# A change to a kernel

A Trainium2 kernel in Tile. Each change is traced through the code before it is run; then its result is given, and at the end why.

## The inputs

From the reference program:

~~~python
D_MODEL = 2048
BATCH = 1
SEQ = 256
DEPTH = 2
N_MIXERS = 2
N_A = (DEPTH + 1) // 2
N_B = DEPTH // 2
S5_WIDTH = D_MODEL
S5_GROUP = 16
S5_GROUPS = S5_WIDTH // S5_GROUP
S5_STATE = 64
S5_DT_MIN = 1e-3
S5_DT_MAX = 1e-1
LRU_WIDTH = ((4 * D_MODEL // 3 + 255) // 256) * 256
LRU_BLOCKS = 16
LRU_BLOCK = LRU_WIDTH // LRU_BLOCKS
LRU_C = 8.0
CONV_WIDTH = 4
FFN_HIDDEN = ((8 * D_MODEL // 3 + 255) // 256) * 256
N_MOD = 6
EPS = 1e-6
kernel_name = "adaln_hybrid_s5_rglru_swiglu"
~~~

The reference program's inputs, by name, type and shape:

~~~text
x: float32 [1, 256, 2048]
c: float32 [1, 2048]
norm_g: float32 [2, 2, 2048]
w_ada: float32 [2, 2048, 12288]
b_ada: float32 [2, 12288]
s5_w_in: float32 [1, 2048, 2048]
s5_lam_re: float32 [1, 128, 64]
s5_lam_im: float32 [1, 128, 64]
s5_log_dt: float32 [1, 128]
s5_b_re: float32 [1, 128, 64, 16]
s5_b_im: float32 [1, 128, 64, 16]
s5_c_re: float32 [1, 128, 16, 64]
s5_c_im: float32 [1, 128, 16, 64]
s5_d: float32 [1, 2048]
s5_w_glu: float32 [1, 2048, 4096]
lru_w_in: float32 [1, 2048, 5632]
lru_conv_w: float32 [1, 4, 1, 2816]
lru_conv_b: float32 [1, 2816]
lru_w_rg: float32 [1, 16, 176, 176]
lru_b_rg: float32 [1, 2816]
lru_w_ig: float32 [1, 16, 176, 176]
lru_b_ig: float32 [1, 2816]
lru_lam: float32 [1, 2816]
lru_w_out: float32 [1, 2816, 2048]
ffn_w_gu: float32 [2, 2048, 11264]
ffn_w_down: float32 [2, 5632, 2048]
final_g: float32 [2048]
~~~

## The kernel

This version passes the check below. Parts that the changes do not touch are left out, as marked.

~~~python
import math
from contextlib import ExitStack
import numpy as np
import concourse.bass as bass
import concourse.tile as tile
from concourse import mybir
from concourse._compat import with_exitstack
from concourse.masks import make_identity
F32 = mybir.dt.float32
F32R = mybir.dt.float32r
I32 = mybir.dt.int32
AF = mybir.ActivationFunctionType
ALU = mybir.AluOpType
ADD, SUB, MUL = ALU.add, ALU.subtract, ALU.mult
PSUM = bass.MemoryType.PSUM
P = 128
T = 256
MAGIC = 12582912.0
LOG2E = 1.4426950408889634
LN2_HI = 0.693359375
LN2_LO = -2.12194440e-4
TWO_PI_A = 6.28125
TWO_PI_B = 0.0019350051879882812
TWO_PI_C = 2.0 * math.pi - TWO_PI_A - TWO_PI_B
PI_LIM = 3.1415925
def bc(ap, axis, n):
    ap = ap.unsqueeze(axis)
    shape = list(ap.shape)
    shape[axis] = n
    return ap.to_broadcast(shape)
# ... lines 31 to 54 left out
class S5:
    def __init__(self, nc, const, gen, ps, lam, bcd, ident):
        self.nc, self.const, self.gen, self.ps = nc, const, gen, ps
        self.lam, self.bcd, self.ident = lam, bcd, ident
        self.work = None
        self.gt = {}
        self.bct = {}
    def load(self):
        self.lam_t = self.const.tile([P, 4, 64], F32, name="s5lam")
        self.nc.sync.dma_start(self.lam_t, self.lam)
    def load_bc(self, t):
        if t < 16:
            bct = self.gen.tile([P, 4, 4, 16], F32, tag="bct", bufs=2, name=f"bct{t}")
            (self.nc.scalar if self.work else self.nc.sync).dma_start(bct, self.bcd[t])
            self.bct[t] = bct
    def prep(self, w):
        nc, c = self.nc, self.const
        v, s = nc.vector, nc.scalar
        N = 64
        lr, li, ldt = (self.lam_t[:, i] for i in range(3))
        self.dsk = self.lam_t[:, 3]
        self.ag = c.tile([P, 2, N, 4], F32, name="s5ag")
        self.al = c.tile([P, 3, N, 5], F32, name="s5al")
        self.dec = c.tile([P, N], F32, name="s5dec")
        self.ph = c.tile([P, 2, 2, N, 8], F32, name="s5ph")
        self.gs = c.tile([P, 2, 4, 4, 32], F32, name="s5gs")
        self.ls = [c.tile([P, 2, 4, 5, 32], F32, name=f"s5ls{i}") for i in range(4)]
        self.d0 = [c.tile([P, 4, 64], F32, name=f"s5d0{i}") for i in range(2)]
        self.T = [c.tile([P, 4, 4, 32], F32, name=f"s5T{i}") for i in range(3)]
        self.id4 = c.tile([P, 32], F32, name="s5id")
# ... lines 85 to 93 left out
        def one(nm):
            return w.tile([P, N], F32, tag=nm, name=nm)
        def two(nm):
            return w.tile([P, 2, N], F32, tag=nm, name=nm)
        mm = w.tile([P, 2, N, 4], F32, name="prm")
        nn = w.tile([P, 2, N, 4], F32, name="prn")
# ... lines 100 to 103 left out
            def wide(x):
                if not k:
                    return bc(x, 1, 2)
                return bc(x, 2, k)
# ... lines 108 to 116 left out
        def normalise(a):
            m = mm[:, :, :, 0]
            v.tensor_tensor(m, a, a, MUL)
            v.tensor_tensor(m[:, 0], m[:, 0], m[:, 1], ADD)
            v.tensor_scalar(m[:, 0], m[:, 0], -0.5, 1.5, MUL, ADD)
            v.tensor_tensor(a, a, bc(m[:, 0], 1, 2), MUL)
# ... lines 123 to 136 left out
        s.activation(hs, r, AF.Sin, scale=0.5)
# ... lines 138 to 201 left out
    def gen_gl(self, t):
# ... lines 203 to 208 left out
        B = [bct[:, i] for i in range(2)]
        C = [bct[:, 2 + i] for i in range(2)]
        m = [g.tile([P, 4, 5, 16], F32, tag=f"gm{i}", bufs=1, name=f"gm{i}_{t}") for i in range(2)]
        def prod(out, a, pw, n):
            e.tensor_tensor(out[:, :, 0:n], bc(a, 2, n), bc(pw, 3, 16), MUL)
# ... lines 214 to 219 left out
        for (x, pr, pi, dst, n, op1, pi2, op2) in (
                (C, alr, ali, self.ls[t % 4], 5, SUB, aln, SUB),
                (B, agr[:, :, 0:3], agi[:, :, 0:3], self.gs, 3, SUB, agi[:, :, 0:3], ADD)):
# ... lines 223 to 228 left out
    def gen_p(self, t):
# ... lines 230 to 233 left out
        pt = g.tile([P, 2, 4, 8, 8], F32, tag="pt", bufs=3, name=f"pt{t}")
# ... lines 235 to 237 left out
        for i in range(2):
            if self.work:
                pm = self.work.tile([P, 2, 4, 8, 8], F32, tag="sm", bufs=1, name=f"pm{i}_{t}")
            else:
                pm = g.tile([P, 2, 4, 128], F32, tag="G", bufs=2, name=f"pm{i}_{t}")
# ... lines 243 to 249 left out
    def gen2(self, t):
# ... lines 251 to 256 left out
        def tr(i):
            if i == 0:
                d["G"] = g.tile([P, 2, 4, 128], F32, tag="G", bufs=2, name=f"G{t}")
            pg = self.ps.tile([P, 4, 128], F32, tag="pg", bufs=1, name=f"pg{t}_{i}")
            for r in range(4):
                nc.tensor.transpose(pg[:, r], gs[:, i, r], self.ident)
            nc.scalar.activation(d["G"][:, i], pg, AF.Copy)
        def tt():
            d["tp"] = pt = self.ps.tile([P, 4, 32], F32, tag="pt", bufs=1, name=f"pt{t}")
            for i in range(2):
                for r in range(4):
                    nc.tensor.matmul(pt[32 * r:32 * r + 32], gs[:, i, r, 3], ls[:, i, r, 0:4], start=(i == 0),
                                     stop=(i == 1), tile_position=(0, 32 * r), skip_group_check=True)
            nc.vector.scalar_tensor_tensor(pt[:, 0], self.id4, self.dsk[:, 4 * t:4 * t + 1], pt[:, 0], MUL, ADD)
        def ev(q):
            for r in range(4):
                nc.scalar.activation(T4[32 * q:32 * q + 32, r, q:4], d["tp"][32 * r:32 * r + 32, 0:4 - q], AF.Copy)
        return [lambda: tr(0), tt, lambda: tr(1), lambda: [ev(q) for q in range(4)]]
    def u2(self, t, u):
        nc = self.nc
        U = self.work.tile([P, 4, 64], F32, tag="U2", bufs=3, name=f"U2_{t}")
        for r in range(4):
            for q in range(4):
                nc.scalar.activation(U[32 * q:32 * q + 32, r], u[32 * r:32 * r + 32, 64 * q:64 * q + 64], AF.Copy)
        self.gt[t]["U"] = U
    def states(self, t):
        if t < 0:
            return [lambda: None] * 5
        nc, w = self.nc, self.work
        v = nc.vector
        d = self.gt[t]
        G, U = d["G"], d["U"]
        st = {}
        def mm(i, rr):
            if i == 0 and rr == 0:
                st["pv"] = self.ps.tile([P, 2, 4, 64], F32, tag="pv", bufs=1, name=f"pv{t}")
            for r in (rr, rr + 1):
                nc.tensor.matmul(st["pv"][:, i, r], G[:, i, r], U[:, r], start=True, stop=True)
        def chain():
            pt = d["pt"].rearrange("p i r a b -> p i (r a b)")
            d0 = d["d0"].rearrange("p r n -> p (r n)")
            vv = st["pv"].rearrange("p i r n -> p i (r n)")
            def wt(nm):
                return w.tile([P, 2, T], F32, tag=nm, bufs=1, name=f"{nm}_{t}")
# ... lines 301 to 307 left out
            S = w.tile([P, 2, 4, 64], F32, tag="S", bufs=2, name=f"S_{t}")
# ... lines 309 to 313 left out
            d["S"] = S
        return [lambda i=i, r=r: mm(i, r) for i in range(2) for r in (0, 2)] + [chain]
    def outs(self, t, done):
        if t < 0:
            return [lambda: None] * 5
        nc = self.nc
        d = self.gt[t]
        ls = self.ls[t % 4]
        st = {}
        def out(r):
            U, S, T4 = d["U"], d["S"], d["T"]
            if r == 0:
                st["py"] = self.ps.tile([P, 4, 64], F32, tag="py", bufs=1, name=f"py{t}")
            py = st["py"]
            nc.tensor.matmul(py[:, r], T4[:, r], U[:, r], start=True, stop=False, skip_group_check=True)
            for j in range(2):
                nc.tensor.matmul(py[:, r, 1:64], ls[:, j, r, 1:5], S[:, j, r, 0:63],
                                 start=False, stop=(j == 1), skip_group_check=True)
        def fin(q):
            for r in range(4):
                done(t, r, q, st["py"][32 * q:32 * q + 32, r])
            if q == 3:
                del self.gt[t]
        return [lambda r=r: out(r) for r in range(4)] + [lambda: [fin(q) for q in range(4)]]
class Stream:
    def __init__(self, nc, raw, spl, items, nraw, npiece, cond, condz, ones, raw_mod):
        self.nc, self.raw, self.spl = nc, raw, spl
        self.items, self.nraw, self.npiece = items, nraw, npiece
        self.cond, self.condz, self.ones, self.mod = cond, condz, ones, raw_mod
        self.loaded = 0
        self.done = 0
        self.tiles = {}
        self.pieces = []
        self.live = 0
        self.part = 0
        self.ps = self.ew = None
        self.bank = None
        self.rows = None
        self.late = False
    def load(self, upto):
        while self.loaded < min(upto, len(self.items)):
            kind, ap, n = self.items[self.loaded]
            t = self.raw.tile([P, 2048], F32, tag="raw", name=f"raw{self.loaded}")
            nk = n if kind == "w" else 16
            self.nc.sync.dma_start(t[:, 0:nk * P], ap)
            self.tiles[self.loaded] = t
            self.loaded += 1
    def step(self):
        nc = self.nc
        i = self.done
        self.load(i + self.nraw)
        kind, _, n = self.items[i]
        t = self.tiles[i]
        if kind != "w":
            getattr(self, "ada_" + kind)(t, n)
            self.done += 1
            return
        h = (n + 1) // 2
        a, b = ((0, h), (h, n))[self.part]
        k = b - a
        wh = self.spl.tile([P, 8, P], F32R, tag="wh", name=f"wh{i}_{a}")
        wl = self.spl.tile([P, 8, P], F32R, tag="wl", name=f"wl{i}_{a}")
        src = t[:, a * P:b * P]
        dh = wh[:, 0:k].rearrange("p k m -> p (k m)")
        nc.scalar.activation(dh, src, AF.Copy)
        nc.vector.tensor_tensor(wl[:, 0:k].rearrange("p k m -> p (k m)"), src, dh.bitcast(F32), SUB)
        for j in range(k):
            self.pieces.append((wh[:, j], wl[:, j], j == k - 1))
        self.live += 1
        self.part += 1
        if self.part == 2:
            self.part = 0
            self.done += 1
    def ada_a(self, t, n):
        self.nc.vector.tensor_tensor_reduce(t, t, self.cond, 1.0, 0.0, MUL, ADD, self.mod[:, n:n + 1])
    def ada_p(self, t, n):
        nc = self.nc
        q = n % 4
        if q == 0:
            self.bank = self.ps.tile([P, 512], F32, tag="pa", bufs=1, name=f"pa{n}")
        for c in range(4):
            nc.tensor.matmul(self.bank[32 * c:32 * c + 32], self.condz[:, 4 * q + c], t[:, 512 * c:512 * c + 512],
                             start=(q == 0), stop=(q == 3), tile_position=(0, 32 * c), skip_group_check=True)
        if q == 1:
            self.rows_out()
        if q == 3:
            rows = self.ew.tile([P, 512], F32, tag="par", bufs=1, name=f"par{n}")
            nc.scalar.activation(rows, self.bank, AF.Copy)
            self.rows = (rows, n)
    ada_q = ada_p
    def cols(self, dst, src):
        if self.late:
            self.nc.vector.tensor_copy(dst, src)
        else:
            self.nc.scalar.activation(dst, src, AF.Copy)
    def rows_out(self):
        if self.rows:
            nc, (rows, n) = self.nc, self.rows
            pc = self.ps.tile([P, 4], F32, tag="pc", bufs=1, name=f"pc{n}")
            for j in range(4):
                nc.tensor.matmul(pc[:, j:j + 1], rows[:, j * P:j * P + P], self.ones[:, 0:1], start=True, stop=True)
            self.cols(self.mod[:, n - 3:n + 1], pc)
            self.rows = None
    def fill(self, n):
        while n and self.done < len(self.items) and self.items[self.done][0] == "q":
            self.step()
            n -= 1
    def upto(self, n):
        while self.done < n:
            self.step()
    def ahead(self, n=1000):
        while n and self.done < len(self.items):
            kind = self.items[self.done][0]
            if kind == "q" or kind == "w" and self.live >= self.npiece:
                return
            self.step()
            n -= 1
    def next(self):
        if not self.pieces:
            self.ahead()
        self.cur = self.pieces.pop(0)
        return self.cur[0], self.cur[1]
    def used(self):
        if self.cur[2]:
            self.live -= 1
            self.ahead()
    def take(self, n):
        while len(self.pieces) < n:
            self.step()
        out, self.pieces = self.pieces[:n], self.pieces[n:]
        return out
    def free(self, n):
        self.live -= n
        self.ahead()
class Model:
    def __init__(self, ctx, tc, d, out):
        self.ctx, self.tc, self.nc, self.d, self.out = ctx, tc, tc.nc, d, out
        self.side = []
    def pump(self, n=1):
        while self.side and n:
            try:
                next(self.side[0])
                n -= 1
            except StopIteration:
                self.side.pop(0)
    def mac(self, bank, w, x, first, last):
        mm = self.nc.tensor.matmul
        wh, wl = w
        if first:
            mm(bank, wh, x, start=True, stop=False, skip_group_check=True)
            mm(bank[:, 0], wl, x[:, 0], start=False, stop=False, skip_group_check=True)
        else:
            mm(bank[:, 0], wl, x[:, 0], start=False, stop=False, skip_group_check=True)
            mm(bank, wh, x, start=False, stop=last, skip_group_check=True)
    def product(self, ps, rhs, nk, name):
        bank = self.bank(ps, name)
        for k in range(nk):
            self.mac(bank, self.st.next(), rhs(k), k == 0, k == nk - 1)
            self.st.used()
        return bank
    def product2(self, banks, rhs, nk=16, n=16, after={}, lead=0):
        w = [[], []]
        for k in range(nk + lead):
            if k < nk and k % n == 0:
                t = self.st.take(2 * n)
                w[0] += t[:n]
                w[1] += t[n:]
            for i, j in ((0, k), (1, k - lead)):
                if 0 <= j < nk:
                    self.mac(banks[i], w[i][j][0:2], rhs(j), j == 0, j == nk - 1)
                    if w[i][j][2]:
                        self.st.free(1)
            for f in after.get(k, ()):
                f()
    def bank(self, ps, name):
        return ps.tile([P, 2, T], F32, tag="mm", name=name)
    def halves(self, pool, bank, dst, name):
        nc = self.nc
        lo = pool.tile([P, T], F32, tag="evlo", bufs=2, name=f"lo_{name}")
        nc.scalar.activation(lo, bank[:, 1], AF.Copy)
        nc.vector.tensor_tensor(dst, bank[:, 0], lo, ADD)
    def split(self, dst, src):
        self.nc.scalar.activation(dst[:, 0], src, AF.Copy)
        self.nc.vector.tensor_tensor(dst[:, 1], src, dst[:, 0].bitcast(F32), SUB)
    def mods(self, layer, which):
        b = layer * 96 + which * 16
        m = self.mod[:, b:b + 16]
        self.nc.vector.tensor_tensor(m, self.modr[:, b:b + 16], self.bada[:, b:b + 16], ADD)
        return m
    def scale(self, layer, which):
        sc = self.mods(layer, 3 * which + 1)
        self.sh = self.mods(layer, 3 * which)
        self.gsc = self.gscs[:, layer, which]
        self.nc.vector.scalar_tensor_tensor(self.gsc, sc, 1.0, self.ng[:, 2 * layer + which], ADD, MUL)
    def sq_add(self, k, e=None):
        nc = self.nc
        e = e or nc.vector
        if k == 0:
            nc.scalar.activation(self.acc, self.X[:, k], AF.Square)
            return
        sq = self.sqp.tile([P, T], F32, tag="sq", bufs=2, name=f"sq{k}")
        nc.scalar.activation(sq, self.X[:, k], AF.Square)
        if k < 15:
            e.tensor_tensor(self.acc, self.acc, sq, ADD)
        self.sq = sq
    def norm_stat(self, ps, name):
        nc = self.nc
        var = self.sqp.tile([P, 2], F32, tag="var", bufs=1, name=f"var_{name}")
        rs = self.sqp.tile([P, 2], F32, tag="rs", bufs=1, name=f"rs_{name}")
        bank = self.bank(ps, f"nrm_{name}")
        for h in range(2):
            nc.tensor.matmul(bank[:, 0, h:h + 1], self.acc[:, h * P:h * P + P], self.ones[:, 0:1],
                             start=(h == 0), stop=False, skip_group_check=True)
        yield
        for h in range(2):
            nc.tensor.matmul(bank[:, 0, h:h + 1], self.sq[:, h * P:h * P + P], self.ones[:, 0:1],
                             start=False, stop=(h == 1), skip_group_check=True)
        nc.vector.tensor_scalar(var, bank[:, 0, 0:2], 1.0 / 2048.0, 1e-6, MUL, ADD)
        nc.gpsimd.tensor_tensor(rs, var, self.mhalf, ALU.pow)
        yield
        bank = self.bank(ps, f"nrb_{name}")
        for h in range(2):
            nc.tensor.matmul(bank[:, 0, h * P:h * P + P], rs[:, h:h + 1].to_broadcast([P, P]), self.ident,
                             start=True, stop=True)
        self.rs = bank[:, 0]
    def norm_apply(self, rs, name):
        nc, st = self.nc, self.st
        ts = {}
        def scaled(k):
            ts[k] = self.ew.tile([P, T], F32, tag="nt1", bufs=4, name=f"nt{name}_{k}")
            nc.scalar.activation(ts[k], self.X[:, k], AF.Copy, scale=self.gsc[:, k:k + 1])
        rsb = self.ew.tile([P, T], F32, tag="rsb", bufs=1, name=f"rsb_{name}")
        for k in (1, 3, 5):
            scaled(k)
        nc.scalar.activation(rsb, rs, AF.Copy)
        def norm(k):
            if k >= 16:
                return
            if k % 2:
                nc.gpsimd.tensor_tensor(ts[k], ts[k], rsb, MUL)
            else:
                ts[k] = self.ew.tile([P, T], F32, tag="nt0", bufs=2, name=f"nt{name}_{k}")
                nc.vector.scalar_tensor_tensor(ts[k], self.X[:, k], self.gsc[:, k:k + 1], rs, MUL, MUL)
            nc.scalar.activation(self.H[:, k, 0], ts[k], AF.Identity, bias=self.sh[:, k:k + 1])
        def low(k):
            nc.vector.scalar_tensor_tensor(self.H[:, k, 1], ts[k], self.sh[:, k:k + 1],
                                           self.H[:, k, 0].bitcast(F32), ADD, SUB)
        norm(0)
        norm(1)
        norm(2)
        scaled(7)
        for k in range(0, 16, 2):
            low(k)
            norm(k + 3)
            norm(k + 4)
            low(k + 1)
            if k + 9 < 16:
                scaled(k + 9)
            if k == 4:
                st.fill(4)
    def modulate(self, ps, name):
        st = self.st
        stat = self.norm_stat(ps, name)
        next(stat)
        st.fill(1)
        next(stat)
        st.fill(1)
        next(stat, None)
        st.fill(1)
        self.norm_apply(self.rs, name)
        banks = [self.bank(ps, f"{name}_first{i}") for i in range(2)]
        self.product2(banks, self.rhs_h)
        st.rows_out()
        return banks
    def rhs_h(self, k):
        return self.H[:, k]
    def ffn(self, layer, perm, nxt):
        nc, tc = self.nc, self.tc
        with ExitStack() as c:
            hp = c.enter_context(tc.tile_pool(name=f"ffn{layer}", bufs=1))
# ... lines 594 to 596 left out
            hid = hp.tile([P, 22, 2, T], F32R, name=f"hid{layer}")
            for half in range(2):
                for j in range(22):
                    nm = f"{layer}_{half}_{j}"
                    if j == 0 and half == 0:
                        bg, bu = first
                    else:
                        bg = self.product(ps, self.rhs_h, 16, f"g{nm}")
                        bu = self.product(ps, self.rhs_h, 16, f"u{nm}")
                    g = hp.tile([P, T], F32, tag="g", bufs=2, name=f"gs{nm}")
                    u = hp.tile([P, T], F32, tag="u", bufs=2, name=f"us{nm}")
                    self.halves(hp, bg, g, f"g{nm}")
                    nc.scalar.activation(g, g, AF.Silu)
                    self.halves(hp, bu, u, f"u{nm}")
                    nc.vector.tensor_tensor(u, g, u, MUL)
                    self.split(hid[:, j], u)
                    self.pump()
                if half == 0:
                    g2 = self.mods(layer, 5)
                elif nxt:
                    self.scale(*nxt)
                for m in range(16):
                    nm = f"{layer}_{half}_{m}"
                    bd = self.product(ps, lambda k: hid[:, k], 22, f"d{nm}")
                    if half == 1 and m:
                        self.sq_add(m - 1)
                    x = self.X[:, m]
                    t = hp.tile([P, T], F32, tag="dt", bufs=2, name=f"dt{nm}")
                    gm = g2[:, m:m + 1]
                    nc.vector.scalar_tensor_tensor(t, bd[:, 1], gm, x, MUL, ADD)
                    if perm and half == 1:
                        nc.vector.scalar_tensor_tensor(
                            x.rearrange("p (m q) -> p q m", q=4), bd[:, 0].rearrange("p (q m) -> p q m", q=4), gm,
                            t.rearrange("p (q m) -> p q m", q=4), MUL, ADD)
                    else:
                        nc.vector.scalar_tensor_tensor(x, bd[:, 0], gm, t, MUL, ADD)
                    self.pump()
                if half == 1:
                    self.sq_add(15)
    def s5_layer(self):
        nc, tc, d = self.nc, self.tc, self.d
        st = self.st
        Y = self.X
        with ExitStack() as c:
            const = c.enter_context(tc.tile_pool(name="s5c", bufs=1))
            gen = c.enter_context(tc.tile_pool(name="s5g", bufs=1))
            s5ps = c.enter_context(tc.tile_pool(name="s5ps", bufs=1, space=PSUM))
            mm = c.enter_context(tc.tile_pool(name="s5mm", bufs=2, space=PSUM))
            s5 = S5(nc, const, gen, s5ps, d["s5lam"], d["s5bc"], self.ident)
            s5.load()
            st.load(NRAW)
            nc.sync.dma_start(self.ng, d["gains"])
            nc.sync.dma_start(self.bada, d["bada"])
# ... lines 650 to 652 left out
            def ready(a, b):
                for m in (0, 16):
                    nc.vector.tensor_tensor(self.mod[:, m + a:m + b], self.modr[:, m + a:m + b],
                                            self.bada[:, m + a:m + b], ADD)
                self.sh, self.gsc = self.mod[:, 0:16], self.gscs[:, 0, 0]
                nc.vector.scalar_tensor_tensor(self.gsc[:, a:b], self.mod[:, 16 + a:16 + b], 1.0,
                                               self.ng[:, 0, a:b], ADD, MUL)
            def low(k):
                nc.vector.tensor_tensor(self.H[:, k, 1], nts[k % 8], self.H[:, k, 0].bitcast(F32), SUB)
            def norm(a, b):
                for k in range(a, b):
                    x, gsc, sh = self.X[:, k], self.gsc[:, k:k + 1], self.sh[:, k:k + 1]
                    nc.scalar.activation(self.H[:, k, 0], x, AF.Identity, bias=sh, scale=gsc)
                    (nc.gpsimd if k % 2 else nc.vector).tensor_scalar(nts[k % 8], x, gsc, sh, MUL, ADD)
                    if k > a:
                        low(k - 1)
                low(b - 1)
            stat = self.norm_stat(mm, "s5")
            with tc.tile_pool(name="s5prep", bufs=1) as pw:
                prep = s5.prep(pw)
                for i in range(18):
                    st.step()
                    if i == 3:
                        nc.sync.dma_start(self.X, d["x"])
                    for _ in range(2):
                        next(prep, None)
                    if i >= 10:
                        self.sq_add(2 * i - 20, nc.gpsimd)
                        self.sq_add(2 * i - 19, nc.gpsimd)
                for _ in prep:
                    pass
            next(stat)
            st.step()
            next(stat)
            s5.gen_gl(0)
            s5.gen_p(0)
            s5.work = c.enter_context(tc.tile_pool(name="s5w", bufs=1))
            nts = [s5.work.tile([P, 2, T], F32, tag=nm, bufs=n, name=f"{nm}{i}_n")
                   for nm, n in (("S", 2), ("sm", 1), ("sn", 1)) for i in range(n)]
            nts = [t[:, i] for t in nts for i in range(2)]
            for i in range(19, 28):
                st.step()
                if i == 21:
                    next(stat, None)
                    for k in range(16):
                        nc.vector.tensor_tensor(self.X[:, k], self.X[:, k], self.rs, MUL)
                if i == 25:
# ... lines 700 to 702 left out
                    s5.gen_gl(1)
            st.late = True
            st.step()
            st.step()
            def into(bank, k):
                wh, wl = st.next()
                h = self.H[:, k]
                nc.tensor.matmul(bank, wh, h[:, 0], start=(k == 0), stop=False)
                nc.tensor.matmul(bank, wh, h[:, 1], start=False, stop=False)
                nc.tensor.matmul(bank, wl, h[:, 0], start=False, stop=(k == 15))
            def in_bank(t):
                return mm.tile([P, 2, T], F32, tag="mm", name=f"in{t}")[:, 0]
# ... lines 715 to 719 left out
            norm(4, 8)
            st.step()
            ready(8, 12)
            norm(8, 12)
            st.step()
            for k in range(7):
                into(bank, k)
                st.used()
            st.step()
            g = s5.gen2(1)
            for k in range(7, 12):
                into(bank, k)
                if k > 7:
                    st.used()
                if k == 8:
                    g[0]()
# ... lines 736 to 741 left out
            st.live -= 1
            st.ahead()
            def gelu(t, r, q, py):
                nc.scalar.activation(Y[32 * r:32 * r + 32, t, 64 * q:64 * q + 64], py, AF.Gelu_apprx_tanh)
            late = []
            cut = [0]
            def upto(n):
                for k in range(cut[0], n):
                    self.split(self.H[:, k], Y[:, k])
                cut[0] = max(n, cut[0])
            for t in range(16):
                o, a, g = s5.outs(t - 2, gelu), s5.states(t - 1), s5.gen2(t + 1) if t else g
                fill = {0: late, 3: a[0:2], 4: a[2:4], 5: a[4:], 6: o[0:1], 7: o[1:2], 8: o[2:3], 9: o[3:4],
                        10: o[4:], 11: g[0:1], 12: g[1:2], 13: g[2:3]}
                if t == 0:
                    fill = {}
                else:
                    bank = in_bank(t)
                if t == 15:
                    fill[8] = fill.pop(5) + fill[8]
                late = g[3:]
                for k in range(0 if t else 12, 16):
                    into(bank, k)
                    if t == 15 and k == 15:
                        s5.u2(t, bank)
                    st.used()
                    if t == 15 and 3 < k < 11:
                        upto(k - 3)
                    for f in fill.get(k, ()):
# ... lines 771 to 778 left out
            def rhs(k):
                if k < 14:
                    upto(14)
                return self.H[:, k]
            out14, st15, out15 = s5.outs(14, gelu), s5.states(15), s5.outs(15, gelu)
            after = {3: st15, 5: out14 + [lambda: upto(15)], 13: out15 + [lambda: upto(16), st.rows_out]}
            banks = [mm.tile([P, 2, T], F32, tag="mm", name=f"glu{i}") for i in range(2)]
            self.product2(banks, rhs, after=after, lead=4)
            g1 = self.mods(0, 2)
            v, g = self.acc, s5.work.tile([P, 2, T], F32, tag="sm", bufs=1, name="gg0")
            lo = s5.work.tile([P, 2, T], F32, tag="sn", bufs=1, name="lo0")
            for i, o in enumerate((v, g[:, 0])):
                nc.scalar.activation(lo[:, i], banks[i][:, 1], AF.Copy)
                nc.vector.tensor_tensor(o, banks[i][:, 0], lo[:, i], ADD)
            nc.scalar.activation(g[:, 0], g[:, 0], AF.Sigmoid)
            nc.vector.scalar_tensor_tensor(v, v, g1[:, 0:1], g[:, 0], MUL, MUL)
    def glu(self):
        nc, ps, d, g1 = self.nc, self.ps, self.d, self.mod[:, 32:48]
        with self.tc.tile_pool(name="glu", bufs=1) as wk:
            nc.scalar.dma_start(self.X, d["x"])
            V, G = {}, {}
            def gate(m):
                if m:
                    nc.scalar.activation(G[m], G[m], AF.Sigmoid)
            def add(m):
                if m:
                    nc.vector.scalar_tensor_tensor(V[m], V[m], g1[:, m:m + 1], G.pop(m), MUL, MUL)
                nc.vector.tensor_tensor(self.X[:, m], self.X[:, m], V.pop(m), ADD)
            V[0] = self.acc
            for m in range(1, 16):
                bv = self.product(ps, self.rhs_h, 16, f"v{m}")
                if m > 1:
                    self.sq_add(m - 2)
                gate(m - 1)
                V[m] = wk.tile([P, T], F32, tag="v", bufs=2, name=f"vv{m}")
                self.halves(wk, bv, V[m], f"v{m}")
                bg = self.product(ps, self.rhs_h, 16, f"gt{m}")
                if m == 15:
                    self.scale(0, 1)
                add(m - 1)
                G[m] = wk.tile([P, T], F32, tag="g", bufs=2, name=f"gg{m}")
                self.halves(wk, bg, G[m], f"gt{m}")
            gate(15)
            self.sq_add(14)
            add(15)
            self.sq_add(15)
    def lru_prep(self, const, pw):
        nc, d, v = self.nc, self.d, self.nc.vector
        self.prm = prm = const.tile([P, 8, 22], F32, name="lrup")
        nc.sync.dma_start(prm, d["lruv"])
        self.nh = const.tile([P, 2, 22], F32, name="lrunh")
        self.hb = const.tile([P, 2, 22], F32, name="lruhb")
        yield
        v.tensor_scalar(self.hb, prm[:, 5:7], 0.5, None, MUL)
        lam = prm[:, 7]
        z, w, q, sm, a = (pw.tile([P, 22], F32, name=f"lp{i}") for i in range(5))
        v.tensor_scalar(z, lam, -1.0, None, MUL)
        v.tensor_tensor(a, lam, z, ALU.min)
        yield from exp_ops(nc, [pw.tile([P, 22], F32, name=f"lex{i}") for i in range(7)], w, a)
        v.tensor_scalar(q, w, 2.0, None, ADD)
        v.reciprocal(q, q)
        v.tensor_tensor(w, w, q, MUL)
        v.tensor_tensor(q, w, w, MUL)
        yield
        v.tensor_scalar(sm, q, 1.0 / 17, None, MUL)
        for i in range(15, 1, -2):
            v.scalar_tensor_tensor(sm, sm, 1.0 / i, q, ADD, MUL)
        yield
        v.tensor_scalar(sm, sm, 1.0, 2.0, ADD, MUL)
        v.tensor_tensor(sm, sm, w, MUL)
        v.scalar_tensor_tensor(sm, z, 0.0, sm, ALU.max, ADD)
        v.tensor_scalar(self.nh[:, 0], sm, -2.0, None, MUL)
        v.tensor_scalar(self.nh[:, 1], sm, -4.0, None, MUL)
    def lru_layer(self):
        nc, tc, d = self.nc, self.tc, self.d
        v, s, e = nc.vector, nc.scalar, nc.gpsimd
        with ExitStack() as c:
            big = c.enter_context(tc.tile_pool(name="lrub", bufs=1))
            ps = self.ps
            prm = self.prm
            xb = big.tile([P, 22, T], F32, name="xb")
            xr = [big.tile([P, T + 4], F32, name=f"xr{i}") for i in range(2)]
            for i in range(2):
                v.memset(xr[i][:, 0:4], 0.0)
            with tc.tile_pool(name="lrun", bufs=1) as nw:
                self.ew = nw
                first = self.modulate(ps, "lru")
            rps = c.enter_context(tc.tile_pool(name="lrurps", bufs=2, space=PSUM))
            wk = c.enter_context(tc.tile_pool(name="lruw", bufs=1))
            offs = [0]
            for j in range(22):
                offs.append(offs[-1] + len(lru_ks(j)))
            wri = {}
            def load_ri(j):
                if j < 22:
                    n = offs[j + 1] - offs[j]
                    wri[j] = wk.tile([P, 4, 2, P], F32, tag="wri", bufs=2, name=f"wri{j}")
                    nc.sync.dma_start(wri[j][:, 0:n], d["lruri"][:, offs[j]:offs[j + 1]])
            load_ri(0)
            load_ri(1)
            R = [dict() for _ in range(22)]
            G = [dict() for _ in range(22)]
            def wt(nm, j, bufs):
                return wk.tile([P, T], F32, tag=nm, bufs=bufs, name=f"{nm}{j}")
            def r0(j):
                ks = lru_ks(j)
                w = wri.pop(j)
                R[j]["ps"] = rps.tile([P, 2, T], F32, tag="ri", bufs=2, name=f"ri{j}")
                for i in range(2):
                    for a, k in enumerate(ks):
                        nc.tensor.matmul(R[j]["ps"][:, i], w[:, a, i], xb[:, k],
                                         start=(a == 0), stop=(a == len(ks) - 1))
                load_ri(j + 2)
            def r1(j):
                r = R[j]
                for nm in ("tr", "ti", "tau", "ex"):
                    r[nm] = wt(nm, j, 4 if nm != "tr" else 2)
                for i, nm in enumerate(("tr", "ti")):
                    s.activation(r[nm], r["ps"][:, i], AF.Tanh, bias=self.hb[:, i, j:j + 1], scale=0.5)
                for i, (nm, f) in enumerate((("tau", AF.Tanh), ("ex", AF.Exp))):
                    n = self.nh[:, i, j:j + 1]
                    s.activation(r[nm], r["tr"], f, bias=n, scale=n)
            def r2(j):
                r = R[j]
                r["a"] = wt("av", j, 4)
                tau, ex, a = r["tau"], r["ex"], r["a"]
                v.tensor_scalar(ex, ex, 0.5, 0.5, MUL, ADD)
                v.scalar_tensor_tensor(r["ti"], r["ti"], 1.0, xb[:, j], ADD, MUL)
                v.scalar_tensor_tensor(a, tau, -1.0, ex, ADD, MUL)
                v.scalar_tensor_tensor(ex, a, 2.0, ex, ADD, MUL)
                v.scalar_tensor_tensor(a, tau, 1.0, ex, ADD, MUL)
            def r3(j):
                if j % 2 == 0:
                    return
                for i in (j - 1, j):
                    s.activation(R[i]["tau"], R[i]["tau"], AF.Sqrt, scale=-1.0)
                for i in (j - 1, j):
                    r = R[i]
                    e.tensor_tensor(r["ti"], r["ti"], r["ex"], MUL)
                    e.tensor_tensor(r["tau"], r["tau"], r["ti"], MUL)
            def r4(j):
                if j % 2 == 0:
                    return
                for i in (j - 1, j):
                    v.tensor_tensor_scan(xb[:, i], R[i]["a"], R[i]["tau"], 0.0, MUL, ADD)
                    R[i].clear()
            def g0(j):
                G[j]["ps"] = self.product(ps, self.rhs_h, 16, f"lg{j}")
            def g1(j):
                G[j]["g"] = wt("gl", j, 3)
                self.halves(wk, G[j]["ps"], G[j]["g"], f"lg{j}")
            def g2(j):
                s.activation(G[j]["g"], G[j]["g"], AF.Gelu_apprx_tanh)
            def g3(j):
                v.tensor_tensor(xb[:, j], G[j]["g"], xb[:, j], MUL)
                G[j].clear()
                if j < 6:
                    self.split(dst[j], xb[:, j])
            ext = big.tile([P, 6, 2, T], F32R, name="yext")
            dst = [ext[:, k] for k in range(6)] + [self.H[:, k] for k in range(16)]
            def x0(j):
                if j < 2:
                    bank = first[j]
                else:
                    bank = self.product(ps, self.rhs_h, 16, f"xb{j}")
                x = xr[j % 2]
                self.halves(wk, bank, x[:, 4:], f"xb{j}")
                s.activation(xb[:, j], x[:, 4:], AF.Identity, bias=prm[:, 4, j:j + 1], scale=prm[:, 3, j:j + 1])
                for q in range(2, -1, -1):
                    v.scalar_tensor_tensor(xb[:, j], x[:, 1 + q:1 + q + T], prm[:, q, j:j + 1], xb[:, j], MUL, ADD)
            steps = ((x0, 0), (g0, 22), (r0, 4), (r4, 7), (r3, 6), (r2, 5), (r1, 4), (g3, 24), (g2, 23), (g1, 22))
            for it in range(46):
                for f, lag in steps:
# ... lines 952 to 954 left out
            def y(k):
                while ys[0] < min(k + 6, 22):
                    self.split(dst[ys[0]], xb[:, ys[0]])
                    ys[0] += 1
                return dst[k]
            wo = [self.bank(ps, f"wo{i}") for i in range(2)]
            self.product2(wo, y, 22, 11)
            g1v = self.mods(1, 2)
            for m in range(16):
                if m == 14:
                    self.scale(1, 1)
                bd = wo[m] if m < 2 else self.product(ps, lambda k: dst[k], 22, f"wo{m}")
                if m:
                    self.sq_add(m - 1)
                x = self.X[:, m]
                t = wk.tile([P, T], F32, tag="dt", bufs=2, name=f"dto{m}")
                gm = g1v[:, m:m + 1]
                v.scalar_tensor_tensor(t, bd[:, 1], gm, x, MUL, ADD)
                v.scalar_tensor_tensor(x, bd[:, 0], gm, t, MUL, ADD)
            self.sq_add(15)
    def run(self):
        nc, tc, ctx, d = self.nc, self.tc, self.ctx, self.d
        const = ctx.enter_context(tc.tile_pool(name="const", bufs=1))
        main = ctx.enter_context(tc.tile_pool(name="main", bufs=1))
        raw = ctx.enter_context(tc.tile_pool(name="raw", bufs=NRAW))
        spl = ctx.enter_context(tc.tile_pool(name="spl", bufs=NPIECE))
        self.ident = const.tile([P, P], F32, name="ident")
        make_identity(nc, self.ident)
        self.ones = const.tile([P, P], F32, name="ones")
        nc.vector.memset(self.ones, 1.0)
        self.mhalf = const.tile([P, 2], F32, name="mhalf")
        nc.vector.memset(self.mhalf, -0.5)
        condz = const.tile([P, 16, 32], F32, name="condz")
        nc.vector.memset(condz, 0.0)
        condt = const.tile([P, 16], F32, name="condt")
        nc.sync.dma_start(condt, d["ct"])
        nc.scalar.activation(condz[:, :, 0], condt, AF.Silu)
        self.bada = const.tile([P, 192], F32, name="bada")
        self.ng = const.tile([P, 5, 16], F32, name="ng")
        self.modr = const.tile([P, 192], F32, name="modr")
        self.mod = const.tile([P, 192], F32, name="mod")
        self.gscs = const.tile([P, 2, 2, 16], F32, name="gscs")
        self.acc = const.tile([P, T], F32, name="acc")
        self.sqp = const
        cond = main.tile([P, 2048], F32, name="cond")
        self.X = main.tile([P, 16, T], F32, name="X")
        self.H = main.tile([P, 16, 2, T], F32R, name="H")
        def ada(a, b):
            return [(KINDS[n], d["wada"][n], n) for n in range(a, b)]
        def mix(w, a, num, den=1, lead=0):
            o, a = [], list(a)
            acc = 0
            for i, x in enumerate(w):
                o.append(x)
                acc += num if i >= lead else 0
                while a and acc >= den:
                    o.append(a.pop(0))
                    acc -= den
            return o + a
        win = [("w", d["s5win"][m], 16) for m in range(16)]
        wglu = [("w", d["s5glu"][m], 16) for m in range(32)]
        gu = [[[("w", d[f"gu{l}"][h, m], 16) for m in range(44)] for h in range(2)] for l in range(2)]
        dn = [[[("w", d[f"dn{l}"][h, m], 11) for m in range(32)] for h in range(2)] for l in range(2)]
        lin = [("w", d["lruin"][m], 16) for m in range(44)]
        lout = [("w", d["lruout"][m], 11) for m in [0, 2, 1, 3] + list(range(4, 32))]
        early = ada(32, 60)
        ps, rest = ([x for x in early if x[0] == k] for k in "pa")
        pairs = [x for ab in zip(ps[4:], rest) for x in ab]
        items = [x for i in range(0, 16, 4) for x in ada(i, i + 4) + win[:i // 12] + ada(i + 16, i + 20)]
        items += win[1:3] + mix(win[3:], ps[0:4] + pairs, 28, 13)
        items += mix(wglu, ada(60, 80), 2, 3, 2) + gu[0][0][:2] + ada(80, 84) + mix(gu[0][0][2:], ada(84, 96), 1, 2)
        items += mix(dn[0][0], ada(96, 108), 3, 8) + mix(gu[0][1], ada(108, 134), 12, 20)
        items += mix(dn[0][1], ada(134, 140) + ada(144, 150), 3, 8)
        items += lin[:2] + ada(140, 144) + lin[2:22]
        items += mix(lin[22:], ada(150, 164), 2, 3) + mix(lout, ada(164, 176), 1, 2, 4)
        items += gu[1][0][:2] + ada(176, 180) + mix(gu[1][0][2:], ada(180, 192), 1, 2)
        items += dn[1][0] + gu[1][1] + dn[1][1]
        assert sorted(x[2] for x in items if x[0] != "w") == list(range(192))
        self.st = Stream(nc, raw, spl, items, NRAW, NPIECE, cond, condz, self.ones, self.modr)
        self.cond = cond
        self.st.ps = ctx.enter_context(tc.tile_pool(name="side", bufs=1, space=PSUM))
        self.st.ew = const
        self.s5_layer()
        self.ps = ctx.enter_context(tc.tile_pool(name="mm", bufs=4, space=PSUM))
        self.glu()
        with ExitStack() as c:
            lp = c.enter_context(tc.tile_pool(name="lrup", bufs=1))
            self.side.append(self.lru_prep(lp, lp))
            self.ffn(0, True, (1, 0))
            self.lru_layer()
        self.ffn(1, False, None)
        for _ in self.norm_stat(self.ps, "fin"):
            pass
# ... lines 1048 to 1051 left out
NRAW = 4
NPIECE = 4
KINDS = "p" * 32 + "ppppaaaappppaaaappppaaaapppp" + "a" * 20 + "q" * 4 + "a" * 56 + "q" * 4 + "a" * 32 + "q" * 4 + "a" * 12
def lru_ks(j):
    b0, b1 = (128 * j) // 176, (128 * j + 127) // 176
    return list(range((176 * b0) // 128, (176 * (b1 + 1) - 1) // 128 + 1))
@with_exitstack
def trunk(ctx, tc, d, out):
    with tc.manual_schedule():
        Model(ctx, tc, d, out).run()
def lay_out(i):
    def blocks(w, nk):
        K, M = w.shape
        return w.reshape(K // (P * nk), nk, P, M // P, P).transpose(3, 0, 2, 1, 4).reshape(-1, P, nk * P)
    def pair(w, nk):
        b = blocks(w, nk)
        h = b.shape[0] // 2
        return np.stack([b[:h], b[h:]], 1).reshape(b.shape)
    def cols(a):
        a = a.reshape(a.shape[:-1] + (a.shape[-1] // P, P))
        return np.moveaxis(a, -1, 0)
# ... lines 1073 to 1084 left out
    o["bada"] = cols(i["b_ada"]).reshape(P, 192)
    o["gains"] = cols(np.concatenate([i["norm_g"].reshape(4, 2048), i["final_g"][None]], 0))
    o["s5win"] = blocks(i["s5_w_in"][0], 16)
    o["s5glu"] = pair(i["s5_w_glu"][0], 16)
    def states(a):
        return a.reshape(64, 2, 64).transpose(1, 2, 0).reshape(P, 64)
    ldt = np.broadcast_to(i["s5_log_dt"][0][:, None], (P, 64))
    dsk = np.repeat(i["s5_d"][0].reshape(16, P).T, 4, axis=1)
    o["s5lam"] = np.stack([states(i["s5_lam_re"][0]), states(i["s5_lam_im"][0]), states(ldt), dsk], 1)
    def group(a):
        return a.reshape(16, 4, 2, 64, 16).transpose(0, 2, 3, 1, 4).reshape(16, P, 4, 16)
# ... lines 1096 to 1117 left out
def kernel(**inputs):
# ... lines 1119 to 1122 left out
    for name, a in lay_out({k: np.asarray(v) for k, v in inputs.items()}).items():
        arrays[f"in_{name}"] = a
        d[name] = nc.dram_tensor(f"in_{name}", a.shape, mybir.dt.from_np(a.dtype), kind="ExternalInput").ap()
    out = nc.dram_tensor("out_0_dram", (16, P, T), F32, kind="ExternalOutput").ap()
# ... lines 1127 to 1132 left out
~~~

## The check

Each version is built for the chip and then run in the instruction-level simulator with its race detector on. The run must end, and the outputs must be finite and agree with the reference within bounds. A version can fail by a data race, a semaphore race, a deadlock, NaN or inf, wrong values, a read of memory that it has not written, or a refusal by the build. The simulator fills memory that was never written with NaN and refuses most reads of bytes that still belong to an earlier tile. Tile gives a tile its slot at its first write; tiles of one tag take their slots in the order in which the code first writes them, while other ready work may be reordered; a deadlock over slots is found when the kernel is built. The race detector takes semaphore waits and drains, with what follows from them, as order. Queue order serves between TensorE's matmuls and transposes, except in the row-tile case below; on another engine it does not order a compute instruction's write after an earlier compute instruction's read, whatever the distance. It also counts as data races, when nothing orders them, two engines on one PSUM bank and 32-partition quadrant, reads included; two matmuls from different row tiles of one tiling mode into one bank and quadrant; and two Pool instructions in which different Q7 cores both read or both write the same 16 partitions, the cores being counted from each operand's start partition. A wait on an engine's compute instruction covers its earlier compute instructions. Most reads of SBUF or PSUM bytes last written under another tensor's name are refused, padding included.

## Change 1, to the kernel above

~~~diff
--- before.py
+++ after.py
@@ -350,6 +350,7 @@
         self.bank = None
         self.rows = None
         self.late = False
+        self.early = set()
     def load(self, upto):
         while self.loaded < min(upto, len(self.items)):
             kind, ap, n = self.items[self.loaded]
@@ -367,6 +368,7 @@
         if kind != "w":
             getattr(self, "ada_" + kind)(t, n)
             self.done += 1
+            self.skip()
             return
         h = (n + 1) // 2
         a, b = ((0, h), (h, n))[self.part]
@@ -384,6 +386,7 @@
         if self.part == 2:
             self.part = 0
             self.done += 1
+            self.skip()
     def ada_a(self, t, n):
         self.nc.vector.tensor_tensor_reduce(t, t, self.cond, 1.0, 0.0, MUL, ADD, self.mod[:, n:n + 1])
     def ada_p(self, t, n):
@@ -400,7 +403,6 @@
             rows = self.ew.tile([P, 512], F32, tag="par", bufs=1, name=f"par{n}")
             nc.scalar.activation(rows, self.bank, AF.Copy)
             self.rows = (rows, n)
-    ada_q = ada_p
     def cols(self, dst, src):
         if self.late:
             self.nc.vector.tensor_copy(dst, src)
@@ -415,9 +417,15 @@
             self.cols(self.mod[:, n - 3:n + 1], pc)
             self.rows = None
     def fill(self, n):
-        while n and self.done < len(self.items) and self.items[self.done][0] == "q":
-            self.step()
-            n -= 1
+        for i in range(self.done, self.loaded):
+            if n and self.items[i][0] == "q" and i not in self.early:
+                self.ada_p(self.tiles[i], self.items[i][2])
+                self.early.add(i)
+                n -= 1
+        self.skip()
+    def skip(self):
+        while self.done in self.early:
+            self.done += 1
     def upto(self, n):
         while self.done < n:
             self.step()
@@ -433,10 +441,11 @@
             self.ahead()
         self.cur = self.pieces.pop(0)
         return self.cur[0], self.cur[1]
-    def used(self):
+    def used(self, wait=False):
         if self.cur[2]:
             self.live -= 1
-            self.ahead()
+            if not wait:
+                self.ahead()
     def take(self, n):
         while len(self.pieces) < n:
             self.step()
@@ -465,11 +474,11 @@
         else:
             mm(bank[:, 0], wl, x[:, 0], start=False, stop=False, skip_group_check=True)
             mm(bank, wh, x, start=False, stop=last, skip_group_check=True)
-    def product(self, ps, rhs, nk, name):
+    def product(self, ps, rhs, nk, name, last=False):
         bank = self.bank(ps, name)
         for k in range(nk):
             self.mac(bank, self.st.next(), rhs(k), k == 0, k == nk - 1)
-            self.st.used()
+            self.st.used(last and k == nk - 1)
         return bank
     def product2(self, banks, rhs, nk=16, n=16, after={}, lead=0):
         w = [[], []]
@@ -569,8 +578,11 @@
             low(k + 1)
             if k + 9 < 16:
                 scaled(k + 9)
-            if k == 4:
+            if k == 2:
+                st.ahead()
+                st.load(st.done + 4)
                 st.fill(4)
+                st.ahead()
     def modulate(self, ps, name):
         st = self.st
         stat = self.norm_stat(ps, name)
@@ -617,7 +629,7 @@
                     self.scale(*nxt)
                 for m in range(16):
                     nm = f"{layer}_{half}_{m}"
-                    bd = self.product(ps, lambda k: hid[:, k], 22, f"d{nm}")
+                    bd = self.product(ps, lambda k: hid[:, k], 22, f"d{nm}", half == 1 and m == 15)
                     if half == 1 and m:
                         self.sq_add(m - 1)
                     x = self.X[:, m]
@@ -802,10 +814,10 @@
                     nc.scalar.activation(G[m], G[m], AF.Sigmoid)
             def add(m):
                 if m:
-                    nc.vector.scalar_tensor_tensor(V[m], V[m], g1[:, m:m + 1], G.pop(m), MUL, MUL)
+                    nc.vector.scalar_tensor_tensor(V[m], V[m], g1[:, m:m + 1], G[m], MUL, MUL)
                 nc.vector.tensor_tensor(self.X[:, m], self.X[:, m], V.pop(m), ADD)
             V[0] = self.acc
-            for m in range(1, 16):
+            for m in range(1, 15):
                 bv = self.product(ps, self.rhs_h, 16, f"v{m}")
                 if m > 1:
                     self.sq_add(m - 2)
@@ -813,14 +825,24 @@
                 V[m] = wk.tile([P, T], F32, tag="v", bufs=2, name=f"vv{m}")
                 self.halves(wk, bv, V[m], f"v{m}")
                 bg = self.product(ps, self.rhs_h, 16, f"gt{m}")
-                if m == 15:
-                    self.scale(0, 1)
                 add(m - 1)
                 G[m] = wk.tile([P, T], F32, tag="g", bufs=2, name=f"gg{m}")
                 self.halves(wk, bg, G[m], f"gt{m}")
-            gate(15)
+            bg = self.product(ps, self.rhs_h, 16, "gt15")
+            self.sq_add(13)
+            gate(14)
+            g = wk.tile([P, T], F32, tag="g", bufs=2, name="gg15")
+            self.halves(wk, bg, g, "gt15")
+            add(14)
+            bv = self.product(ps, self.rhs_h, 16, "v15", True)
+            self.scale(0, 1)
+            nc.scalar.activation(g, g, AF.Sigmoid)
             self.sq_add(14)
-            add(15)
+            nc.vector.tensor_scalar(g, g, g1[:, 15:16], None, MUL)
+            v = wk.tile([P, T], F32, tag="v", bufs=2, name="vv15")
+            self.halves(wk, bv, v, "v15")
+            nc.vector.tensor_tensor(v, v, g, MUL)
+            nc.vector.tensor_tensor(self.X[:, 15], self.X[:, 15], v, ADD)
             self.sq_add(15)
     def lru_prep(self, const, pw):
         nc, d, v = self.nc, self.d, self.nc.vector
@@ -963,7 +985,7 @@
             for m in range(16):
                 if m == 14:
                     self.scale(1, 1)
-                bd = wo[m] if m < 2 else self.product(ps, lambda k: dst[k], 22, f"wo{m}")
+                bd = wo[m] if m < 2 else self.product(ps, lambda k: dst[k], 22, f"wo{m}", m == 15)
                 if m:
                     self.sq_add(m - 1)
                 x = self.X[:, m]
@@ -1012,7 +1034,7 @@
                     acc -= den
             return o + a
         win = [("w", d["s5win"][m], 16) for m in range(16)]
-        wglu = [("w", d["s5glu"][m], 16) for m in range(32)]
+        wglu = [("w", d["s5glu"][m], 16) for m in [*range(30), 31, 30]]
         gu = [[[("w", d[f"gu{l}"][h, m], 16) for m in range(44)] for h in range(2)] for l in range(2)]
         dn = [[[("w", d[f"dn{l}"][h, m], 11) for m in range(32)] for h in range(2)] for l in range(2)]
         lin = [("w", d["lruin"][m], 16) for m in range(44)]
~~~

### Trace

1. The hunks, in order.
 - `Stream.__init__`: a Python set `early`.
 - `step`: two `self.skip()` calls, one after an ada item, one after a weight's second half.
 - `ada_q = ada_p` removed.
 - `fill`: scans `range(self.done, self.loaded)` and runs `ada_p` on "q" items out of order (tags `raw`, `pa`, `par`). New `skip`.
 - `used(wait)`, `product(last)`: the last piece of a product may leave out `ahead()`.
 - `norm_apply`: at `k == 2` (was 4): `ahead`, `load(done + 4)`, `fill(4)`, `ahead` (tags `wh`, `wl`, `raw`).
 - `ffn`, `lru_layer`: pass `last` for the final product.
 - `glu`: loop to 14, then gt15 before v15; tags `g`, `v`, `evlo`, `mm`; `G.pop(m)` becomes `G[m]`.
 - `wglu`: blocks 30 and 31 swapped.

2. Does any path still need `ada_q`? `step` does `getattr(self, "ada_" + kind)`, so reaching a "q" item would stop the build. Callers of `step` are `ahead` (returns on "q"), `take`, `upto`, and the S5 layer, in its loops at the start and in single calls after them. `KINDS` puts q at 80..83, 140..143 and 176..179. Each group follows the first two weights of the next modulated product. The S5 steps end far before 80. `take` remains to be counted.

3. State at the end of `glu`. The item order there is v15's weight (position 31), a79, gu0, gu1, q80..q83: `mix(wglu, ada(60, 80), 2, 3, 2)` gives 30·2/3 = 20 ada items, the last one after the last weight. `NPIECE` = 4. Before v15 begins, gt15's last `used` leaves v15a, v15b, gu0a, gu0b live. After v15a, live is 3 and `ahead` makes gu1a. After v15b, `used(True)` lowers live to 3 without `ahead`. So `pieces` holds gu0a, gu0b, gu1a; `part` = 1; `done` = i, the index of gu1.

4. Are the q tiles loaded for the early `fill(1)`? The step for gu1a ran `self.load(i + self.nraw)` with 4, so i..i+3 are loaded: gu1, q80, q81, q82, four raw slots. The three `fill(1)` calls take i+1, i+2, i+3. `skip` leaves `done` at i, which is not in `early`. The loaded range supplies them exactly.

5. At `k == 2`: `ahead` sees gu1 as "w" with live 3, steps gu1b (its `load(i + 4)` adds nothing), live 4, `done` i+1, and `skip` moves it to i+4. It returns there on q83. `load(i + 8)` loads q83 and i+5..i+7 into the four `raw` slots, held until then by gu1 and q80..q82. Could this wait in a circle? Every reader of those four slots (the ACT copies and DVE subtractions of gu1a and gu1b, the q80..q82 matmuls) is issued earlier in the code. gu1b's `wh`/`wl` slots belonged to v15b, whose matmuls are also earlier. No cycle.

6. `fill(4)` then runs q83: `stop=(q == 3)`, ACT copies the bank to `par`, `rows` is set, `done` becomes i+5. The closing `ahead` meets a weight with live 4 and returns. The `pa` bank gets q80, q81, q82, q83 in that order, so `start` falls on q = 0. As the Trainium skill says, matmuls complete in program order and the has_written bits are cleared per bank and quadrant; the four `32 * c` outputs lie in separate quadrants. The accumulation holds.

7. Does `rows_out` in q81 act on old rows? `self.rows` was emptied in the S5 tail by `st.rows_out` in `after[13]`; later ada items up to 79 are "a". For 140 and 176 the earlier group was emptied by `st.rows_out()` at the end of `modulate`. It is `None` each time.

8. Now `take(32)` in `product2`: pieces are gu0a, gu0b, gu1a, gu1b, of 8 each, 32 in all. No step is made, so `ada_q` stays unreached. `rows_out` follows and fills modr 80..83; `mods(0, 5)`, which covers 80..95, comes after.

9. Second group: `mix(dn[0][1], ..., 3, 8)` gives 12 ada items over 32 weights, then lin0, lin1, q140..q143. dn blocks have halves of 6 and 5; the final half of m = 15 is the only one left, with lin0a, lin0b, lin1a after it. The state equals step 3's. `mods(1, 2)` reads 128..143 after `rows_out`. Third group: the lout mix spends its 12 ada items early, then gu0, gu1, q176..q179; `m == 15` passes `last`. `product2(wo, y, 22, 11)` takes 22 twice from lout, not reaching q. The last ffn ends the items, so the omitted `ahead` is harmless.

10. In `glu`, do weights match products? `pair` interleaves value and gate, so 30 is v15 and 31 is gt15. The list ends 31, 30 and the code runs gt15 then v15. Blocks 0 and 1 went to the S5 `product2`; m = 1..14 uses 2..29.

11. Tiles: `gg15` is the next `g` tile after gg13 and gg14; gg13 was last read by `add(13)` in trip 14, before. `vv15` takes vv13's slot, also read by then. Does `G[m]` without `pop` keep a slot? `Stream.tiles` keeps every raw tile in the same way while `raw` rotates through four slots, so a Python reference does not hold one.

12. Arithmetic: g = sigmoid(gate)·g1[15], v·g, added to `X[:, 15]`: the old product regrouped. `tensor_scalar(g, g, g1[:, 15:16], None, MUL)` has an SBUF [P, 1] scalar, legal on VectorE. `g1` columns 32..47 were written by `mods(0, 2)` in the S5 layer.

13. Squares: trips 2..14 add 0..12, then 13 (X[13] updated by `add(13)` in trip 14), 14 after `add(14)`, 15 after the new add. `acc` is first overwritten by `sq_add(0)` in trip 2, after `add(0)` used it as `V[0]`. `self.sq` ends as square 15. All sixteen are counted once.

14. `scale(0, 1)` after v15 reads modr 48..79. Column 79 is written by a79, which step 3 places before v15 starts. `sh` and `gsc` are ready before `norm_apply`. PSUM: `mm` keeps 4 banks, `pa` and `pc` one each; nothing grows. Lines 594 to 596 of `ffn` are left out, but the visible `bg, bu = first` and the `modulate` method make the order likely.

15. Weighing: no race is added outside the tile dependencies, no slot cycle, no stale read. The riskiest new access is the out-of-order read of q raw tiles while gu1 is half split; `load(i + 4)` from gu1a's step together with `skip` closes it. The forecast is a pass, with a small remainder for slot handling in the builder.

Verdict before the run: it passes the check (chance of passing: 88 in 100).

### Result

The version passed the check.

## Why change 1 passed

A near version was refused by the build:

~~~text
AssertionError: scalar_tensor_tensor partition size mismatch: AP[0] has 128 partitions, AP[2] has 256 partitions
  line 1073, in trunk: Model(ctx, tc, d, out).run()
  line 1051, in run: self.glu()
  line 826, in glu: add(14)
  line 807, in add: nc.vector.scalar_tensor_tensor(V[m], V[m], g1[:, m:m + 1], G[m], MUL, MUL)
~~~

From that version to this one (the hunks that bear on the fault; 6 others are left out):

~~~diff
--- before.py
+++ after.py
@@ -822,15 +832,15 @@
             self.sq_add(13)
             gate(14)
-            G = wk.tile([P, T], F32, tag="g", bufs=2, name="gg15")
-            self.halves(wk, bg, G, "gt15")
+            g = wk.tile([P, T], F32, tag="g", bufs=2, name="gg15")
+            self.halves(wk, bg, g, "gt15")
             add(14)
             bv = self.product(ps, self.rhs_h, 16, "v15", True)
             self.scale(0, 1)
-            nc.scalar.activation(G, G, AF.Sigmoid)
+            nc.scalar.activation(g, g, AF.Sigmoid)
             self.sq_add(14)
-            nc.vector.tensor_scalar(G, G, g1[:, 15:16], None, MUL)
+            nc.vector.tensor_scalar(g, g, g1[:, 15:16], None, MUL)
             v = wk.tile([P, T], F32, tag="v", bufs=2, name="vv15")
             self.halves(wk, bv, v, "v15")
-            nc.vector.tensor_tensor(v, v, G, MUL)
+            nc.vector.tensor_tensor(v, v, g, MUL)
             nc.vector.tensor_tensor(self.X[:, 15], self.X[:, 15], v, ADD)
             self.sq_add(15)
~~~

The message fixes one place: the closure `add` and the name `G`. `glu` sets `V, G = {}, {}`, and `add` looks up `G[m]` in that enclosing variable when it is called. The near version wrote `G = wk.tile([P, T], ...)` before `add(14)`, so the name held a [128, 256] tile. Indexing it with 14 picks one partition and leaves 256 as the first axis. The builder then compared 128 partitions of AP[0] with 256 of AP[2] and refused the `scalar_tensor_tensor`. The rule comes from the code (Python's closure lookup) and the message (equal partition sizes).

This version names the tile `g`. `G` stays the dictionary, and `add(14)` finds the tile stored in trip 14 by `G[m] = wk.tile(...)`. `gate(14)` runs before the new tile is made in both versions.

The other delicate place is the early q read. After `used(True)` gu1 is half split, and `fill` takes q80 to q82 from `self.tiles`, loaded by `load(i + self.nraw)`. `skip` later moves `done` past them, and q83 follows at `k == 2`. That order keeps `start` and `stop` right and leaves exactly 32 pieces for `take`.

On a chip. No chip run of this version is shown, and a pass in the simulator leaves that open.

The trace in hindsight. The forecast was right. Steps 3 to 8 decided the early fill: recounted, the loaded range is gu1, q80, q81, q82; three `fill(1)` calls take the q items; `skip` goes to q83; four pieces of 8 give 32.

One gap remains: step 11 asked of `G[m]` only whether it keeps a slot, not which object the closure's `G` names at `add(14)`, which was the near version's fault. The printed `g` avoids it, and this version does not have that fault.

The pass settles the slot doubt of steps 5 and 11 for this build. Step 14 rested partly on the left-out start of `ffn`, and said so.

To carry over. When a loop's last trip is unrolled inside a function with closures, check that no new assignment rebinds a name, such as `G`, that a closure called later still looks up.
